# A change to a kernel

A Trainium2 kernel in raw Bass. Each change is traced through the code before it is run; then its result is given, and at the end why.

## The inputs

From the reference program:

~~~python
D_MODEL = 1024
BATCH = 1
SEQ = 1024
DEPTH = 1
MIX_WIDTH = D_MODEL
POOL_WINDOWS = (2, 4, 8, 16)
N_POOL_GROUPS = 4
POOL_WIDTH = D_MODEL // 4
POOL_GROUP = POOL_WIDTH // N_POOL_GROUPS
CONV_WIDTH = D_MODEL // 4
CONV_HEADS = 4
CONV_K = 3
HEAD_DIM = 64
N_Q_HEADS = (D_MODEL // 2) // HEAD_DIM
N_KV_HEADS = 2
GQA_GROUP = N_Q_HEADS // N_KV_HEADS
Q_WIDTH = N_Q_HEADS * HEAD_DIM
KV_WIDTH = N_KV_HEADS * HEAD_DIM
WINDOW = 128
BLOCK = 128
IN_SIZES = (POOL_WIDTH, CONV_WIDTH, CONV_WIDTH, CONV_WIDTH, Q_WIDTH, KV_WIDTH, KV_WIDTH)
IN_WIDTH = POOL_WIDTH + 3 * CONV_WIDTH + Q_WIDTH + 2 * KV_WIDTH
D_FF = 2816
EPS = 1e-6
NEG_INF = -1e30
kernel_name = "hybrid_pool_conv_swa_sink_block"
_drawn_inputs = setup_inputs
def setup_inputs(seed: int = 0) -> dict:
    key = jax.random.key(seed)
    ks = jax.random.split(key, 16)
    f32 = jnp.float32
    def nrm(k, shape, scale):
        return jax.random.normal(k, shape, f32) * scale
    def gain(k, width):
        return 1.0 + 0.1 * jax.random.normal(k, (DEPTH, width), f32)
    return {
        "x": nrm(ks[0], (BATCH, SEQ, D_MODEL), 1.0),
        "norm_mix_pre": gain(ks[1], D_MODEL),
        "w_in": nrm(ks[2], (DEPTH, D_MODEL, IN_WIDTH), D_MODEL ** -0.5),
        "pool_w": nrm(ks[3], (DEPTH, N_POOL_GROUPS, POOL_GROUP, POOL_GROUP), POOL_GROUP ** -0.5),
        "pool_scale": gain(ks[4], POOL_WIDTH),
        "conv_w": nrm(ks[5], (DEPTH, CONV_K, CONV_WIDTH), CONV_K ** -0.5),
        "attn_sinks": nrm(ks[6], (DEPTH, N_Q_HEADS), 0.5),
        "w_o": nrm(ks[7], (DEPTH, MIX_WIDTH, D_MODEL), MIX_WIDTH ** -0.5),
        "norm_mix_post": gain(ks[8], D_MODEL),
        "norm_ffn_pre": gain(ks[9], D_MODEL),
        "ffn_w_up": nrm(ks[10], (DEPTH, D_MODEL, 2 * D_FF), D_MODEL ** -0.5),
        "ffn_conv_w": nrm(ks[11], (DEPTH, CONV_K, 2 * D_FF), CONV_K ** -0.5),
        "ffn_conv_b": nrm(ks[12], (DEPTH, 2 * D_FF), 0.02),
        "ffn_w_down": nrm(ks[13], (DEPTH, D_FF, D_MODEL), D_FF ** -0.5),
        "norm_ffn_post": gain(ks[14], D_MODEL),
    }
def setup_inputs(seed=0):
    import zlib
    import numpy as np
    out = dict(_drawn_inputs(seed))
    spreads = {}
    factors = {'attn_sinks': 8.0, 'ffn_conv_b': 3.532}
    for name, (base, spread) in spreads.items():
        noise = np.random.default_rng([zlib.crc32(name.encode()), seed]).standard_normal(out[name].shape)
        drawn = base * np.exp(spread * noise) if base else spread * noise
        out[name] = __import__('jax').numpy.asarray(drawn.astype(out[name].dtype))
    for name, factor in factors.items():
        out[name] = (out[name] * factor).astype(out[name].dtype)
    return out
~~~

## The kernel

This version passes the check below. Parts that the changes do not touch are left out, as marked.

~~~python
from contextlib import ExitStack
import concourse.bass as bass
import numpy as np
from concourse import mybir
F32 = mybir.dt.float32
F32R = mybir.dt.float32r
U32 = mybir.dt.uint32
ALU = mybir.AluOpType
ACT = mybir.ActivationFunctionType
AX = mybir.AxisListType
P = 128
SEQ = 1024
DM = 1024
KD = DM // P
NT = SEQ // P
HALF = 512
IN_W = 1792
NIN = IN_W // P
DFF = 2816
NF = DFF // P
# ... lines 21 to 23 left out
QK_SCALE = HD ** -0.5
# ... lines 25 to 27 left out
RAW = 4
SPLIT = 2
W_O0 = NIN
UP0 = W_O0 + KD
DOWN0 = UP0 + 2 * NF
IN_ORDER = (12, 13, 8, 9, 10, 11, 0, 1, 4, 6, 2, 5, 7, 3)
UNIT = [(b, kv) for kv in range(2) for b in range(3)]
UNIT += [(b, kv) for b in range(3, NT) for kv in range(2)]
UNITS = len(UNIT)
# ... lines 37 to 43 stand in the diff
                 (3, 0, False), (4, 4, False))
STEPS = 7 * HK
# ... lines 46 to 51 left out
def build(nc, consts, x, norm_mix_pre, w_in, pool_w, pool_scale, conv_w, attn_sinks, w_o,
# ... lines 53 to 58 left out
    s_dram = {i: nc.dram_tensor(f"s{i}_dram", (HK * P, HALF), F32, kind="Internal").ap()
# ... lines 60 to 68 left out
    with ctx:
        def alloc(stack, name, shape, dt=F32):
            return stack.enter_context(nc.sbuf_tensor(name, shape, dt))
        def sem(name):
            return ctx.enter_context(nc.semaphore(name))
# ... lines 74 to 85 left out
        wraw = alloc(ctx, "wraw", [P, RAW, DM])
        whi = alloc(ctx, "whi", [P, SPLIT, DM], F32R)
        wlo = alloc(ctx, "wlo", [P, SPLIT, DM], F32R)
# ... lines 89 to 100 left out
        h2hi = alloc(h2, "h2hi", [P, NT, KD, P], F32R)
        h2lo = alloc(h2, "h2lo", [P, NT, KD, P], F32R)
# ... lines 103 to 151 left out
        r_hi = [alloc(x2_, f"r_hi{i}", [P, 4, 4, P], F32R) for i in range(4)]
        r_lo = [alloc(x2_, f"r_lo{i}", [P, 4, 4, P], F32R) for i in range(4)]
        w2hi = alloc(x2_, "w2hi", [P, 2, DM], F32R)
        w2lo = alloc(x2_, "w2lo", [P, 2, DM], F32R)
        w_sums = alloc(x2_, "w_sums", [P, 4, HALF])
        yg = alloc(x2_, "yg", [P, 2, SEQ])
        yv = alloc(x2_, "yv", [P, 2, SEQ])
# ... lines 159 to 161 left out
        r_full = [alloc(x2a, f"r_full{i}", [P, 4, HALF]) for i in range(4)]
        x2a.close()
        x3_ = ExitStack()
# ... lines 165 to 170 stand in the diff
        def banks(b, n=2):
            return ps[:, b:b + n, :].rearrange("p b c -> p (b c)")
# ... lines 173 to 180 left out
        def conv_tap(j, c):
            at = 4 * NF + 2 + 2 * j + c
            return par_a[:, at:at + 1]
        def ffn_tap(j, f):
            return par_b[:, bass.ds(f, 1)] if j == 2 else par_a[:, bass.ds(2 * NF * j + f, 1)]
        def ffn_bias(f):
            return par_b[:, bass.ds(2 * NF + f, 1)]
# ... lines 188 to 195 left out
        landed = [sem(f"w_landed{i}") for i in range(RAW)]
# ... lines 197 to 202 left out
        w_summed = sem("down_weight_blocks_added")
        down_landed = [sem(f"down_landed{i}") for i in range(RAW)]
# ... lines 205 to 207 left out
        w_split = sem("w_split")
# ... lines 209 to 218 left out
        ht_split = sem("ht_split")
# ... lines 220 to 248 left out
        wo_norm = sem("wo_normed")
        x2_ready = sem("x2_ready")
# ... lines 251 to 256 stand in the diff
        summed = sem("weight_sums_made")
        u_rounded = sem("weight_entries_rounded")
# ... lines 259 to 262 left out
        yg_started = sem("gate_started")
        yv_started = sem("value_started")
        silu_done = sem("silu_done")
        up_freed = sem("up_convolved")
        act_ready = sem("act_ready")
        sum_ready = sem("act_sum_ready")
# ... lines 269 to 284 left out
        def turn_banks(i):
            return (4 + 2 * (i % 2) if i < NT else 2 + 4 * (i % 2)), 2
# ... lines 287 to 293 left out
        def buffer_saved(engine, p):
            engine.wait_ge(act_saved[p % 2], saved(p))
            if p >= HK:
                engine.wait_ge(act_added[p % 2], added(p))
        def sum_saved_of(engine, p):
            if p < HK:
                engine.wait_ge(sum_saved, 48 * (p + 1))
            else:
# ... lines 302 to 322 stand in the diff
        def pair_banks(pair):
            b = 4 * (pair % 2)
            return b, b + 1, b + 2, b + 3
        @block.sync
        def _(sp):
            def buffer_free(n):
                if not isinstance(n, int) or n >= RAW:
                    sp.wait_ge(w_split, n - RAW + 1)
            def load_in(n):
                c = IN_ORDER[n]
                buffer_free(n)
                sp.dma_start(wraw[:, n % RAW, :].rearrange("p (k c) -> p k c", k=KD),
                             w_in_v[:, :, c * P:(c + 1) * P]).then_inc(landed[n % RAW], 16)
            def load_wo(k):
                n = W_O0 + k
                buffer_free(n)
                sp.dma_start(wraw[:, n % RAW, :], w_o[0, k * P:(k + 1) * P, :])\
                  .then_inc(landed[n % RAW], 16)
            def load_up(n, slot, pair, val):
                buffer_free(n)
                sp.dma_start(wraw[:, slot, :].rearrange("p (k c) -> p k c", k=KD),
                             w_up_v[:, :, bass.ds(pair * P + val * DFF, P)])\
                  .then_inc(landed[slot], 16)
            def load_step(s):
                i, k = divmod(s, HK)
                if s < RAW:
                    sp.wait_ge(u_split, 4 * (SEVEN - 2 + s // 2) + 4)
                else:
                    sp.wait_ge(d_split, s - RAW + 1)
# ... lines 352 to 357 left out
                if s == 2 * HK:
# ... lines 359 to 362 left out
                    sp.wait_ge(w_summed, 16 * 4)
                near, far = slice(k * P, (k + 1) * P), slice((HK + k) * P, (HK + k + 1) * P)
                act_src, w_src = {
                    1: (act_dram[near, 0:HALF], w_down[near, 0:HALF]),
                    2: (act_dram[far, 0:HALF], w_down[far, 0:HALF]),
                    3: (act_dram[far, HALF:], s_dram[4][near, :]),
                    4: (r_dram[4][near, :], w_down[far, HALF:]),
                    5: (r_dram[5][near, :], s_dram[1][near, :]),
                    6: (r_dram[6][near, :], s_dram[2][near, :]),
                    7: (r_dram[7][near, :], s_dram[3][near, :])}[DOWN_PRODUCTS[i][0]]
                raw = step_raw(s)
                sp.dma_start(wraw[:, raw, 0:HALF], act_src).then_inc(down_landed[raw], 16)
                sp.dma_start(wraw[:, raw, HALF:], w_src).then_inc(down_landed[raw], 16)
# ... lines 376 to 383 stand in the diff
                                 w_up_v[:, :, p * P + val * DFF:(p + 1) * P + val * DFF])\
                      .then_inc(landed[n % RAW], 16)
            def save_act(p):
                sp.wait_ge(act_ready, p + 1)
                rows, j = slice(p * P, (p + 1) * P), p % 2
                if p < HK:
                    sp.dma_start(act_dram[rows, 0:HALF], yv[:, j, 0:HALF]).then_inc(act_saved[j], 16)
                    sp.dma_start(r_dram[7][rows, :], yv[:, j, HALF:]).then_inc(act_saved[j], 16)
                    sp.wait_ge(sum_ready, p + 1)
                    for i in (5, 6, 4):
                        sp.dma_start(r_dram[i][rows, :], act_sum).then_inc(sum_saved, 16)
                else:
                    sp.dma_start(act_dram[rows, :], yv[:, j, :]).then_inc(act_saved[j], 16)
# ... lines 397 to 413 left out
            sp.dma_start(par_rows[0:4 * NF, 0, :], taps[0:4 * NF, :]).then_inc(params_in, 16)
# ... lines 415 to 430 left out
            for k in range(KD):
                load_wo(k)
            sp.wait_ge(pv_done, UNITS)
            sp.wait_ge(mix_conv, 3)
            sp.wait_ge(pool_out, 2)
# ... lines 436 to 442 stand in the diff
                sp.dma_start(x2_dram[t * P:(t + 1) * P, :], x2b[:, t % 2, :])\
                  .then_inc(x2_saved[t % 2], 16)
                if t < NT - 1:
                    sp.dma_start(xres[:, :], x_d[(t + 1) * P:(t + 2) * P, :])\
                      .then_inc(xres_in, 16)
# ... lines 448 to 454 stand in the diff
            for s in range(RAW):
                load_step(s)
            save_act(NF - 3)
            save_act(NF - 2)
            for s in range(RAW, 2 * RAW):
                load_step(s)
            save_act(NF - 1)
            for s in range(2 * RAW, STEPS):
# ... lines 463 to 483 left out
        def _(pool):
# ... lines 485 to 487 left out
            def root(i, seen):
                pool.wait_ge(squared, seen)
                pool.tensor_scalar(meansq[:, i:i + 1], sumsq[:, i:i + 1], 1.0 / DM, EPS,
                                   ALU.mult, ALU.add).then_inc(ms_ready, 1)
# ... lines 492 to 501 left out
            pool.wait_ge(ht_split, NT)
            for buf in (pool_u, sum_a, sum_b):
                pool.memset(buf[:, 0:PAD], 0.0).then_inc(pads, 1)
            for i, (d, k) in ((1, (1, 0)), (3, (0, 0)), (2, (0, 0)), (4, (0, 1))):
                pool.dma_start(s_dram[i][:, :], w_down_blocks[d, k]).then_inc(w_copied, 16)
            pool.wait_ge(w_copied, 16 * 4)
            pool.dma_start(s_dram[1][:, :], w_down_blocks[1, 1], accum_op=ALU.add)\
                .then_inc(w_summed, 16)
            pool.dma_start(s_dram[3][:, :], w_down_blocks[1, 0], accum_op=ALU.add)\
                .then_inc(w_summed, 16)
            pool.wait_ge(w_summed, 32)
            pool.dma_start(s_dram[2][:, :], s_dram[1][:, :], accum_op=ALU.add,
                           max_dma_last_dim=4 * HALF).then_inc(w_summed, 16)
            for i in range(NT, 3 * NT):
                root(i, i + 1)
            def whole_quarter(i, out):
                hi, lo = (block_of(h, i).rearrange("p t k c -> p t (k c)") for h in (h2hi, h2lo))
                pool.tensor_tensor(r_full[out][:, :, :], hi, lo, ALU.add).then_inc(quartered, 1)
            def sum_weights(q):
                pair = PLAIN + q
                raw = raw_blocks(pair)
                for val in range(2):
                    n = UP0 + 2 * pair + val
                    pool.wait_ge(landed[n % RAW], 16 * (n // RAW + 1))
                if q >= 1:
                    pool.wait_ge(u_split, 4 * q - 1)
                pool.tensor_tensor(w_sums[:, 0:2, :], raw[:, 0:4:3, :],
                                   raw[:, 2:3, :].broadcast_to([P, 2, HALF]), ALU.add)\
                    .then_inc(summed, 1)
                pool.wait_ge(summed, 3 * q + 1)
                pool.tensor_tensor(w_sums[:, 2, :], w_sums[:, 1, :], raw[:, 0, :], ALU.add)\
                    .then_inc(summed, 1)
# ... lines 534 to 548 stand in the diff
                pool.wait_ge(act_ready, p + 1)
                pool.wait_ge(act_saved[k % 2], saved(k))
                pool.wait_ge(sum_saved, 48 * (k + 1))
                for i in (7, 6):
                    pool.dma_start(r_dram[i][rows, :], yv[:, j, HALF:], accum_op=ALU.add)\
                        .then_inc(act_added[j], 16)
                pool.wait_ge(sum_ready, p + 1)
# ... lines 556 to 561 stand in the diff
            add_act(NF - 1)
            for t in range(4):
                root(3 * NT + t, 3 * NT + 1 + t)
            for t in range(4):
                i = 3 * NT + 4 + t
                pool.wait_ge(squared, 3 * NT + 8 + t + 1)
                pool.tensor_tensor(sumsq[:, i:i + 1], half_sums[:, 2 * t:2 * t + 1],
                                   half_sums[:, 2 * t + 1:2 * t + 2], ALU.add)\
                    .then_inc(halves_added, 1)
                pool.wait_ge(halves_added, t + 1)
                pool.tensor_scalar(meansq[:, i:i + 1], sumsq[:, i:i + 1], 1.0 / DM, EPS,
                                   ALU.mult, ALU.add).then_inc(ms_ready, 1)
# ... lines 574 to 577 left out
        def _(act):
            def round_weight(base, q, hi, slot):
                n = base + RAW * q
                act.wait_ge(landed[base % RAW], 16 * (base // RAW + 1 + q))
                act.activation(hi[:, slot, :], wraw[:, base % RAW, :], ACT.Copy)\
                   .then_inc(w_rounded, 1)
            def round_ring(n):
                r = n if n < W_O0 else n - KD
                if r >= SPLIT:
                    act.wait_ge(proj_done, use_of[r - SPLIT] + 1 + (r - SPLIT == NIN - 1))
                round_weight(n, 0, whi, r % SPLIT)
            def square_x(t):
                act.wait_ge(xin_in[t % 3], 16 * (t // 3 + 1))
                if t >= 2:
                    act.wait_ge(turned, t - 1)
                act.activation(hrow_a[:, t % 2, :], xin[:, t % 3, :], ACT.Square,
# ... lines 594 to 599 stand in the diff
            square_x(1)
            round_ring(0)
# ... lines 602 to 604 left out
            round_ring(1)
# ... lines 606 to 622 left out
            act.activation(v_chan, take(1), ACT.Copy).then_inc(v_ready, 1)
# ... lines 624 to 639 left out
            def exps(u):
# ... lines 641 to 643 left out
                for i in range(4):
                    act.activation(prob[:, u % 2, i, :], s_sb[:, u % 2, i, :], ACT.Exp,
                                   bias=small[:, u % 2, 1, i:i + 1], scale=QK_SCALE,
# ... lines 647 to 673 left out
            def start_conv(c):
                act.wait_ge(conv_v, c + 1)
                act.activation(gate_y[:, :], conv_in[:, :], ACT.Copy,
                               scale=conv_tap(2, c)).then_inc(conv_y, 1)
# ... lines 678 to 697 left out
            def round_mix(t):
# ... lines 699 to 701 left out
                act.activation(mhi[t % 2][:, 4:8, :].rearrange("p (v k) c -> p v (k c)", v=2),
                               mix_att[:, t, :, 0:2, :].rearrange("p v k c -> p v (k c)"),
                               ACT.Copy).then_inc(mix_rounded, 1)
# ... lines 705 to 722 left out
            for t in range(NT):
# ... lines 724 to 727 left out
                act.activation(x2b[:, t % 2, :], banks(src), ACT.Square,
# ... lines 729 to 731 left out
                if t >= 1:
                    round_h(NT + t - 1, h2hi)
                act.wait_ge(x2_ready, t + 1)
# ... lines 735 to 769 stand in the diff
                before = 4 * q + i - RING
                if before >= 0:
                    act.wait_ge(seven_done, 7 * (before // 4) + ENTRY_LAST[before % 4])
                elif (4 * q + i) % RING >= 2:
                    act.wait_ge(up_done, 2 * PLAIN)
                if i in (0, 3):
                    n = UP0 + 2 * pair + (i == 3)
                    act.wait_ge(landed[n % RAW], 16 * (n // RAW + 1))
                    raw = raw_blocks(pair)
                    src = raw[:, 0:2, :] if i == 0 else raw[:, 3:4, :]
                else:
                    act.wait_ge(summed, 3 * q + (1 if i == 1 else 3))
                    src = w_sums[:, 0:2, :] if i == 1 else w_sums[:, 2:4, :]
                out = entry(q, i, False)
                act.activation(out[:, 0:1, :] if i == 3 else out, src, ACT.Copy)\
                   .then_inc(u_rounded, 1)
            def keep(q, which):
# ... lines 787 to 795 stand in the diff
                act.activation(out, ps[:, (v0, g1, v0)[which], :], ACT.Copy).then_inc(kept, 1)
            def start_gate(q):
                pair = PLAIN + q
                act.wait_ge(seven_done, 7 * q + 6)
                act.wait_ge(folded, 3 * q + 3)
                act.activation(yg[:, pair % 2, :], banks(4 * (pair % 2)), ACT.Identity,
                               bias=ffn_bias(pair), scale=ffn_tap(2, pair)).then_inc(yg_started, 1)
            def start_value(q):
                pair = PLAIN + q
                act.wait_ge(seven_done, 7 * q + 7)
                act.wait_ge(folded, 3 * q + 3)
                act.activation(yv[:, pair % 2, :], banks(4 * (pair % 2) + 2), ACT.Identity,
                               bias=neg_bias[:, pair:pair + 1], scale=ffn_tap(2, pair + NF))\
                   .then_inc(yv_started, 1)
            def round_step(s):
                i = s // HK
                before = s - DOWN_RING
                if s < 2:
                    act.wait_ge(seven_done, 7 * (SEVEN - 2) + 6 + s)
                elif s < 4:
                    act.wait_ge(seven_done, 7 * (SEVEN - 1) + 2 + s)
                elif s < DOWN_RING:
                    act.wait_ge(seven_done, 7 * SEVEN)
# ... lines 819 to 822 left out
                act.wait_ge(down_landed[step_raw(s)], 32 * (s // RAW + 1))
                hi, raw = step_place(s, False), wraw[:, step_raw(s), :]
                if i == NEGATED:
                    act.activation(hi[:, 0:HALF], raw[:, 0:HALF], ACT.Copy, scale=-1.0)
                    act.activation(hi[:, HALF:], raw[:, HALF:], ACT.Copy).then_inc(d_rounded, 1)
                else:
                    act.activation(hi, raw, ACT.Copy).then_inc(d_rounded, 1)
            def copy_product(i, t):
                out = {0: ffb[:, t, 0:HALF], 1: ffa[:, t, 0:HALF], 3: ffa[:, t, HALF:]}[i]
                act.wait_ge(bank_done, 4 * i + t + 1)
                act.activation(out, ps[:, t, :], ACT.Copy).then_inc(part_copied, 1)
            def square(src, total, seen):
                if seen > 0:
                    act.wait_ge(squared, 3 * NT + seen)
                act.activation(src[1], src[0], ACT.Square, accum_out=total).then_inc(squared, 1)
# ... lines 838 to 862 stand in the diff
                else:
                    for s in range(4):
                        round_step(s)
                start_gate(q)
            start_value(SEVEN - 1)
            start_silu(NF - 1)
# ... lines 869 to 884 left out
        def _(dve):
            steps = [0]
            def finish_step(instruction):
                instruction.then_inc(dve_step, 1)
                steps[0] = steps[0] + 1
                dve.wait_ge(dve_step, steps[0])
            def low_weight(base, q, hi, lo, slot):
                n = base + RAW * q
                dve.wait_ge(w_rounded, n + 1)
                dve.tensor_tensor(lo[:, slot, :], wraw[:, base % RAW, :], hi[:, slot, :],
                                  ALU.subtract).then_inc(w_split, 1)
            def low_ring(n):
                r = n if n < W_O0 else n - KD
                low_weight(n, 0, whi, wlo, r % SPLIT)
            def norm_x(t):
# ... lines 900 to 902 left out
                dve.scalar_tensor_tensor(hrow_a[:, t % 2, :], xin[:, t % 3, :], rstd[:, t:t + 1],
                                         gain_a[:, :], ALU.mult, ALU.mult)\
                   .then_inc(hrow_ready, 1)
            def low_h(i, hi, lo):
                dve.wait_ge(ht_rounded, i + 1)
                flat = "p k c -> p (k c)"
# ... lines 909 to 914 stand in the diff
            low_h(0, hhi, hlo)
            low_h(1, hhi, hlo)
            norm_x(2)
            low_ring(1)
# ... lines 919 to 941 left out
            dve.tensor_copy(par_a[:, :], ps[:, 6, 0:4 * NF + 8]).then_inc(par_ok, 1)
            dve.tensor_copy(par_b[:, :], ps[:, 7, 0:4 * NF]).then_inc(par_ok, 1)
# ... lines 944 to 1082 left out
            def low_mix(t):
                dve.wait_ge(mix_rounded, t + 1)
                dve.tensor_tensor(mlo[t % 2][:, 0:4, :], mix_pc[:, t, :, :],
                                  mhi[t % 2][:, 0:4, :], ALU.subtract)
                parts = [m[t % 2][:, 4:8, :].rearrange("p (v k) c -> p v (k c)", v=2)
                         for m in (mlo, mhi)]
                dve.tensor_tensor(parts[0], mix_att[:, t, :, 0:2, :]
                                  .rearrange("p v k c -> p v (k c)"), parts[1], ALU.subtract)\
                   .then_inc(mix_split, 1)
# ... lines 1092 to 1094 left out
            for c in range(2):
                dve.wait_ge(proj_done, NIN + 1 + c)
                gate_conv(1, banks(0), slice(4 * c, 4 * c + 4))
                if c == 0:
                    low_mix(0)
                    low_wo(0)
                    low_mix(1)
            for k in range(1, KD):
                low_wo(k)
            dve.wait_ge(gains_mix_in, 32)
            for t in range(NT):
                rows = x2b[:, t % 2, :]
                i = NT + 2 * t
# ... lines 1108 to 1125 stand in the diff
                                                   y[:, 1:], ALU.mult, ALU.add))
                dve.scalar_tensor_tensor(y[:, 2:], src[:, :SEQ - 2], ffn_tap(0, f), y[:, 2:],
                                         ALU.mult, ALU.add).then_inc(up_freed, 1)
            def low_step(s):
                dve.wait_ge(d_rounded, s + 1)
                hi, lo, raw = step_place(s, False), step_place(s, True), wraw[:, step_raw(s), :]
                if s // HK == NEGATED:
                    dve.scalar_tensor_tensor(lo[:, 0:HALF], raw[:, 0:HALF], -1.0, hi[:, 0:HALF],
# ... lines 1134 to 1136 left out
                else:
                    dve.tensor_tensor(lo, raw, hi, ALU.subtract).then_inc(d_split, 1)
            def gate_taps(p):
                dve.wait_ge(yg_started, p + 1)
                add_taps(yg[:, p % 2, :], banks(4 * (p % 2)), p)
            def value_taps(p):
                dve.wait_ge(yv_started, p + 1)
                add_taps(yv[:, p % 2, :], banks(4 * (p % 2) + 2), p + NF)
            def gate_value(p, sign):
                dve.wait_ge(up_freed, 2 * p + 2)
                dve.wait_ge(silu_done, p + 1)
                y, g = yv[:, p % 2, :], yg[:, p % 2, :]
                near, far = slice(0, HALF), slice(HALF, SEQ)
                if p < HK:
                    dve.scalar_tensor_tensor(y[:, near], y[:, near], sign, g[:, near],
                                             ALU.mult, ALU.mult)
                    dve.scalar_tensor_tensor(y[:, far], y[:, far], -sign, g[:, far],
                                             ALU.mult, ALU.mult).then_inc(act_ready, 1)
                else:
                    dve.scalar_tensor_tensor(y, y, sign, g, ALU.mult, ALU.mult)\
                       .then_inc(act_ready, 1)
                dve.wait_ge(act_ready, p + 1)
                if p >= 1:
# ... lines 1160 to 1179 stand in the diff
                hi, lo = entry(q, i, False), entry(q, i, True)
                raw = raw_blocks(PLAIN + q)
                if i == 0:
                    src = raw[:, 0:2, :]
# ... lines 1184 to 1190 stand in the diff
                pair = PLAIN + q
                g0, g1, v0, v1 = pair_banks(pair)
                dve.wait_ge(seven_done, 7 * q + 4 + which)
                dve.wait_ge(kept, 3 * q + 1 + which)
# ... lines 1195 to 1227 stand in the diff
                    low_entry(q + 1, 2)
                    fold(q, 1)
                    low_entry(q + 1, 3)
                else:
                    fold(q, 0)
# ... lines 1233 to 1241 left out
            def add_product(i, t):
                left, right = ffb[:, t, 0:HALF], ffb[:, t, HALF:]
                dve.wait_ge(bank_done, 4 * i + t + 1)
                if i == 2:
                    dve.wait_ge(part_copied, t + 1)
                    dve.tensor_tensor(right, ps[:, 4 + t, :], left, ALU.add).then_inc(part_added, 1)
                elif i == 4:
# ... lines 1249 to 1253 left out
                    dve.scalar_tensor_tensor(ps[:, 4 + t, :], right, -1.0, ffa[:, t, HALF:],
                                             ALU.mult, ALU.subtract).then_inc(part_added, 1)
                else:
                    dve.tensor_tensor(left, ps[:, t, :], left, ALU.add).then_inc(part_added, 1)
            def finish_tile(t):
# ... lines 1259 to 1263 left out
                dve.tensor_tensor(ob[:, t, :], ob[:, t, :], x2f[:, t, :], ALU.add).then_inc(final, 1)
# ... lines 1265 to 1289 left out
        def _(pe):
# ... lines 1291 to 1361 left out
            def score(u):
# ... lines 1363 to 1374 left out
                for e in range(2):
                    for g in range(2):
                        at = g * 2 * P + (first - b + 1) * P
# ... lines 1378 to 1418 left out
            for u in range(SLOTS):
# ... lines 1420 to 1424 left out
                if c == 0:
                    set_free(use_of[n])
                    pe.wait_ge(w_split, n + 1)
# ... lines 1428 to 1446 left out
            def first_two_tiles():
                for k in range(KD // 2):
                    pe.wait_ge(w_split, W_O0 + k + 1)
# ... lines 1450 to 1457 left out
                for t in range(2):
                    for k in range(KD // 2, KD):
                        if t == 0:
                            pe.wait_ge(w_split, W_O0 + k + 1)
                        last = out_channels(t, (k,))
                    last.then_inc(wo_done, 1)
            def out_project(t, ks):
                if ks[0] == 0:
                    pe.wait_ge(mix_split, t + 1)
                    pe.wait_ge(wo_norm, t - 1)
                last = out_channels(t, ks)
                if ks[-1] == KD - 1:
                    last.then_inc(wo_done, 1)
            def turn_x2(t):
                if t == 0:
                    pe.wait_ge(conv_v, 2)
                elif t == 1:
# ... lines 1475 to 1485 stand in the diff
                turn_x2(t - 1)
            def up(i, c, ks=range(KD)):
                return channels(2 * (i % 4) + c, i % 2, h2hi, h2lo, half_of(c), ks)
            pe.wait_ge(wo_norm, NT - 1)
            pe.wait_ge(ht_split, NT + 4)
            pe.wait_ge(w_split, UP0 + 1)
# ... lines 1492 to 1509 stand in the diff
                acc = ps[:, bank, :].rearrange("p (t c) -> p t c", t=4)
                for k in range(4):
                    w = slice(k * P, (k + 1) * P)
                    last = product(acc, w_hi[:, half, w], w_lo[:, half, w], hi[:, :, k, :],
                                   lo[:, :, k, :], fresh and k == 0, k == 3, True)
                last.then_inc(seven_done, 1)
# ... lines 1516 to 1533 stand in the diff
                if q == 0:
                    pe.wait_ge(r_split, 4)
                pe.wait_ge(folded, 3 * q + 2)
                seventh(q, 7, 3, 0, r_hi[3], r_lo[3], v0, False)
            def down_free(i, t):
                if i in (0, 2) and t == 0:
                    pe.wait_ge(up_freed, 2 * NF - (i == 0) * 2)
# ... lines 1541 to 1546 left out
            for i, (_, bank, fresh) in enumerate(DOWN_PRODUCTS):
# ... lines 1548 to 1550 left out
                for ks in groups:
                    for t in range(4):
# ... lines 1553 to 1555 left out
                        for k in ks:
# ... lines 1557 to 1559 left out
                            hi, lo = step_place(s, False), step_place(s, True)
# ... lines 1561 to 1569 left out
def shape_constants():
    at = np.arange(P)
# ... lines 1572 to 1592 left out
~~~

## The check

Each version is built for the chip and then run in the instruction-level simulator with its race detector on. The run must end, and the outputs must be finite and agree with the reference within bounds. A version can fail by a data race, a semaphore race, a deadlock, NaN or inf, wrong values, a read of memory that it has not written, or a refusal by the build. The simulator fills memory that was never written with NaN and refuses most reads of bytes that still belong to an earlier tile. The race detector takes semaphore waits and drains, with what follows from them, as order. Queue order serves between TensorE's matmuls and transposes, except in the row-tile case below; on another engine it does not order a compute instruction's write after an earlier compute instruction's read, whatever the distance. It also counts as data races, when nothing orders them, two engines on one PSUM bank and 32-partition quadrant, reads included; two matmuls from different row tiles of one tiling mode into one bank and quadrant; and two Pool instructions in which different Q7 cores both read or both write the same 16 partitions, the cores being counted from each operand's start partition. A wait on an engine's compute instruction covers its earlier compute instructions. Most reads of SBUF or PSUM bytes last written under another tensor's name are refused, padding included.

## Change 1, to the kernel above

~~~diff
--- before.py
+++ after.py
@@ -37,7 +37,7 @@
 SLOT0 = 5
 SLOTS = 2 * (NIN - SLOT0)
 POOL_SLOT = (8, 10)
-PLAIN = 3
+PLAIN = 1
 SEVEN = NF - PLAIN
 HK = NF // 2
 DOWN_PRODUCTS = ((1, 0, True), (2, 0, False), (7, 4, True), (5, 0, True), (6, 0, False),
@@ -165,6 +165,9 @@
         dhi = alloc(x3_, "dhi", [P, 2, DM], F32R)
         dlo = alloc(x3_, "dlo", [P, 2, DM], F32R)
         x3_.close()
+        r_raw = {0: wraw[:, 0:2, :].rearrange("p s (h c) -> p (s h) c", h=2),
+                 2: wraw[:, 2:4, :].rearrange("p s (h c) -> p (s h) c", h=2),
+                 1: r_full[1][:, :, :], 3: r_full[3][:, :, :]}
         act_sum = cst[:, 0:HALF]
         v_chan = pool_d[:, 1, :]
         ps = ctx.enter_context(nc.psum_tensor("ps", [P, 8, HALF], F32))
@@ -251,6 +254,7 @@
         up_done = sem("up_done")
         neg_ready = sem("neg_bias_ready")
         quartered = sem("h2_quarters_added")
+        r_taken = sem("h2_differences_taken_from_psum")
         r_made = sem("h2_differences_made")
         r_rounded = sem("h2_differences_rounded")
         r_split = sem("h2_differences_split")
@@ -302,21 +306,21 @@
                 engine.wait_ge(sum_added, 16 * (p + 1 - HK))
         def step_place(s, lo):
             at = s % DOWN_RING
-            return (((wlo if lo else whi), (w2lo if lo else w2hi), (dlo if lo else dhi))[at // 2])[:, at % 2, :]
+            return (((w2lo if lo else w2hi), (wlo if lo else whi), (dlo if lo else dhi))[at // 2])[:, at % 2, :]
         def step_raw(s):
             return (DOWN0 + s) % RAW
         def block_of(hi, i):
             tiles, ks = ((slice(0, 4), slice(0, 4)), (slice(0, 4), slice(4, 8)),
-                         (slice(4, 8), slice(4, 8)), (slice(4, 8), slice(0, 4)))[i]
+                         (slice(4, 8), slice(4, 8)))[i]
             return hi[:, tiles, ks, :]
         def entry(q, i, lo):
             at = (4 * q + i) % RING
             if at < 2:
                 return (w2lo if lo else w2hi)[:, at, :].rearrange("p (h c) -> p h c", h=2)
             if at < 4:
-                t = 4 + 2 * (at - 2)
-                return (h2lo if lo else h2hi)[:, t:t + 2, 0:4, :].rearrange("p t k c -> p t (k c)")
-            return (wlo if lo else whi)[:, at - 4, :].rearrange("p (h c) -> p h c", h=2)
+                return (wlo if lo else whi)[:, at - 2, :].rearrange("p (h c) -> p h c", h=2)
+            t = 4 + 2 * (at - 4)
+            return (h2lo if lo else h2hi)[:, t:t + 2, 0:4, :].rearrange("p t k c -> p t (k c)")
         def raw_blocks(pair):
             s = (UP0 + 2 * pair) % RAW
             return wraw[:, s:s + 2, :].rearrange("p s (h c) -> p (s h) c", h=2)
@@ -376,8 +380,8 @@
             def load_pair(p):
                 for val in range(2):
                     n = UP0 + 2 * p + val
-                    if p - 2 < PLAIN:
-                        sp.wait_ge(w_split, n - RAW + 1)
+                    if p <= 2:
+                        sp.wait_ge(r_split, p)
                     else:
                         sp.wait_ge(u_split, 4 * (p - 2 - PLAIN) + 4)
                     sp.dma_start(wraw[:, n % RAW, :].rearrange("p (k c) -> p k c", k=KD),
@@ -436,7 +440,7 @@
             sp.dma_start(gain_b[:, :], norm_ffn_pre.broadcast_to([P, DM]))\
               .then_inc(gains_mix_in, 16)
             sp.dma_start(xres[:, :], x_d[0:P, :]).then_inc(xres_in, 16)
-            for n in range(UP0, UP0 + RAW):
+            for n in range(UP0, UP0 + 2):
                 load_up(n, n % RAW, (n - UP0) // 2, (n - UP0) % 2)
             for t in range(NT):
                 sp.wait_ge(x2_ready, t + 1)
@@ -448,7 +452,7 @@
             sp.wait_ge(hrow_ready, 2 * NT)
             sp.dma_start(gain_a[:, :], norm_ffn_post.broadcast_to([P, DM]))\
               .then_inc(gain_out_in, 16)
-            for p in range(2, NF):
+            for p in range(1, NF):
                 load_pair(p)
                 if p >= 3:
                     save_act(p - 3)
@@ -534,15 +538,12 @@
                 pool.wait_ge(summed, 3 * q + 2)
                 pool.tensor_tensor(w_sums[:, 3, :], w_sums[:, 2, :], raw[:, 1, :], ALU.add)\
                     .then_inc(summed, 1)
-            pool.wait_ge(ht_split, 2 * NT)
             pool.wait_ge(wo_done, NT)
             for q in x2_saved:
                 pool.wait_ge(q, 16 * NT // 2)
-            for i, out in ((0, 0), (3, 2), (2, 1), (1, 3)):
-                whole_quarter(i, out)
-            pool.wait_ge(w_summed, 48)
-            pool.dma_start(s_dram[4][:, :], s_dram[2][:, :], accum_op=ALU.add,
-                           max_dma_last_dim=4 * HALF).then_inc(w_summed, 16)
+            whole_quarter(1, 3)
+            pool.wait_ge(ht_split, 2 * NT)
+            whole_quarter(2, 1)
             def add_act(p):
                 k, j = p - HK, p % 2
                 rows = slice(k * P, (k + 1) * P)
@@ -556,6 +557,10 @@
                 pool.dma_start(r_dram[4][rows, :], act_sum, accum_op=ALU.add).then_inc(sum_added, 16)
             for q in range(SEVEN):
                 sum_weights(q)
+                if q == 5:
+                    pool.wait_ge(w_summed, 48)
+                    pool.dma_start(s_dram[4][:, :], s_dram[2][:, :], accum_op=ALU.add,
+                                   max_dma_last_dim=4 * HALF).then_inc(w_summed, 16)
                 if PLAIN + q - 2 >= HK:
                     add_act(PLAIN + q - 2)
             add_act(NF - 2)
@@ -594,6 +599,12 @@
                                accum_out=sumsq[:, t:t + 1]).then_inc(squared, 1)
             def round_h(i, hi):
                 act.wait_ge(turned, i + 1)
+                if NT <= i < NT + 4:
+                    act.wait_ge(w_split, W_O0 + KD)
+                    act.activation(r_raw[0][:, i - NT, :], ps[:, turn_banks(i)[0], :], ACT.Copy)
+                elif i >= NT + 4:
+                    act.wait_ge(w_split, UP0 + 2)
+                    act.activation(r_raw[2][:, i - NT - 4, :], ps[:, turn_banks(i)[0], :], ACT.Copy)
                 act.activation(hi[:, i % NT, :, :].rearrange("p k c -> p (k c)"),
                                banks(*turn_banks(i)), ACT.Copy).then_inc(ht_rounded, 1)
             square_x(0)
@@ -735,35 +746,28 @@
                 act.activation(hrow_c[:, :], x2b[:, t % 2, :], ACT.Square,
                                accum_out=sumsq[:, NT + 2 * t + 1:NT + 2 * t + 2])\
                    .then_inc(squared, 1)
-                if t in (4, 5):
-                    round_ring(UP0 + t - 4)
+                if t in (3, 4):
+                    round_ring(UP0 + t - 3)
             round_h(2 * NT - 1, h2hi)
-            def plain_step(p):
-                j = p % 2
-                act.wait_ge(up_done, 2 * p + 1)
-                if p + 1 < PLAIN:
-                    round_weight(UP0 + 2 * p + 2, 0, whi, 0)
-                if p >= 2:
-                    act.wait_ge(act_ready, p - 1)
-                act.activation(yg[:, j, :], banks(4 * j), ACT.Identity, bias=ffn_bias(p),
-                               scale=ffn_tap(2, p)).then_inc(yg_started, 1)
-                act.wait_ge(up_done, 2 * p + 2)
-                if p + 1 < PLAIN:
-                    round_weight(UP0 + 2 * p + 3, 0, whi, 1)
-                if p >= 2:
-                    buffer_saved(act, p - 2)
-                    act.wait_ge(sum_ready, p - 1)
-                act.activation(yv[:, j, :], banks(4 * j + 2), ACT.Identity,
-                               bias=ffn_bias(p + NF), scale=ffn_tap(2, p + NF))\
-                   .then_inc(yv_started, 1)
-                start_silu(p)
+            def start_plain(p, val):
+                act.wait_ge(up_done, 2 * p + val + 1)
+                if val == 0:
+                    act.activation(yg[:, p % 2, :], banks(4 * (p % 2)), ACT.Identity,
+                                   bias=ffn_bias(p), scale=ffn_tap(2, p)).then_inc(yg_started, 1)
+                else:
+                    act.activation(yv[:, p % 2, :], banks(4 * (p % 2) + 2), ACT.Identity,
+                                   bias=ffn_bias(p + NF), scale=ffn_tap(2, p + NF))\
+                       .then_inc(yv_started, 1)
             def start_silu(p):
                 act.wait_ge(up_freed, 2 * p + 1)
                 act.activation(yg[:, p % 2, :], yg[:, p % 2, :], ACT.Silu).then_inc(silu_done, 1)
             def round_difference(i):
-                act.wait_ge(r_made, i + 1)
+                if i in (0, 2):
+                    act.wait_ge(r_taken, 4)
+                else:
+                    act.wait_ge(r_made, 1 + i // 2)
                 act.activation(r_hi[i][:, :, :, :].rearrange("p t k c -> p (t k c)"),
-                               r_full[i][:, :, :].rearrange("p t c -> p (t c)"),
+                               r_raw[i].rearrange("p t c -> p (t c)"),
                                ACT.Copy).then_inc(r_rounded, 1)
             def round_entry(q, i):
                 pair = PLAIN + q
@@ -787,9 +791,9 @@
                 pair = PLAIN + q
                 g0, g1, v0, v1 = pair_banks(pair)
                 act.wait_ge(seven_done, 7 * q + which + 1)
-                if which == 0:
+                if which == 0 and pair >= 2:
                     act.wait_ge(act_ready, pair - 1)
-                if which == 2:
+                if which == 2 and pair >= 2:
                     buffer_saved(act, pair - 2)
                     act.wait_ge(sum_ready, pair - 1)
                 out = (yg[:, pair % 2, 0:HALF], yg[:, pair % 2, HALF:], yv[:, pair % 2, 0:HALF])[which]
@@ -838,25 +842,28 @@
             for q in x2_saved:
                 act.wait_ge(q, 16 * NT // 2)
             act.wait_ge(neg_ready, 1)
-            plain_step(0)
-            plain_step(1)
             round_difference(0)
+            round_difference(2)
+            start_plain(0, 0)
             round_entry(0, 0)
-            round_entry(0, 1)
             round_difference(1)
-            plain_step(2)
-            round_difference(2)
-            round_entry(0, 2)
-            round_entry(0, 3)
+            for i in range(1, 4):
+                round_entry(0, i)
             round_difference(3)
+            keep(0, 0)
+            start_plain(0, 1)
+            keep(0, 1)
+            keep(0, 2)
+            start_silu(0)
             for q in range(SEVEN):
                 if q >= 1:
                     start_value(q - 1)
                     start_silu(PLAIN + q - 1)
                 if q + 1 < SEVEN:
                     round_entry(q + 1, 0)
-                for which in range(3):
-                    keep(q, which)
+                if q >= 1:
+                    for which in range(3):
+                        keep(q, which)
                 if q + 1 < SEVEN:
                     for i in range(1, 4):
                         round_entry(q + 1, i)
@@ -909,6 +916,12 @@
                 dve.tensor_tensor(lo[:, i % NT, :, :].rearrange(flat), banks(*turn_banks(i)),
                                   hi[:, i % NT, :, :].rearrange(flat), ALU.subtract)\
                    .then_inc(ht_split, 1)
+                if i >= NT + 4:
+                    t, b = i - NT - 4, turn_banks(i)[0]
+                    dve.tensor_tensor(r_raw[0][:, t, :], r_raw[0][:, t, :], ps[:, b, :],
+                                      ALU.subtract)
+                    dve.tensor_tensor(r_raw[2][:, t, :], ps[:, b + 1, :], r_raw[2][:, t, :],
+                                      ALU.subtract).then_inc(r_taken, 1)
             norm_x(0)
             norm_x(1)
             low_ring(0)
@@ -1108,18 +1121,20 @@
                 dve.wait_ge(rstd_ready, i + 1)
                 dve.scalar_tensor_tensor(rows, banks(wo_bank(t)), rstd[:, i:i + 1], gain_a[:, :],
                                          ALU.mult, ALU.mult).then_inc(wo_norm, 1)
+                if t == 0:
+                    low_mix(2)
                 dve.wait_ge(wo_norm, t + 1)
                 dve.wait_ge(xres_in, 16 * (t + 1))
                 dve.tensor_tensor(rows, rows, xres[:, :], ALU.add).then_inc(x2_ready, 1)
-                if t + 2 < NT:
+                if 0 < t < NT - 2:
                     low_mix(t + 2)
                 if t >= 1:
                     low_h(NT + t - 1, h2hi, h2lo)
                 dve.wait_ge(rstd_ready, i + 2)
                 dve.scalar_tensor_tensor(hrow_c[:, :], rows, rstd[:, i + 1:i + 2], gain_b[:, :],
                                          ALU.mult, ALU.mult).then_inc(hrow_ready, 1)
-                if t in (4, 5):
-                    low_ring(UP0 + t - 4)
+                if t in (3, 4):
+                    low_ring(UP0 + t - 3)
             low_h(2 * NT - 1, h2hi, h2lo)
             def add_taps(y, src, f):
                 finish_step(dve.scalar_tensor_tensor(y[:, 1:], src[:, :SEQ - 1], ffn_tap(1, f),
@@ -1160,20 +1175,11 @@
                     sum_saved_of(dve, p - 1)
                 dve.tensor_tensor(act_sum, y[:, far], y[:, near],
                                   ALU.add if p < HK else ALU.subtract).then_inc(sum_ready, 1)
-            def plain_step(p):
-                if p + 1 < PLAIN:
-                    low_weight(UP0 + 2 * p + 2, 0, whi, wlo, 0)
-                gate_taps(p)
-                if p + 1 < PLAIN:
-                    low_weight(UP0 + 2 * p + 3, 0, whi, wlo, 1)
-                value_taps(p)
-                gate_value(p, 1.0)
-            def made(i):
-                return r_full[i][:, :, :]
             def low_difference(i):
-                dve.wait_ge(r_rounded, i + 1)
-                dve.tensor_tensor(r_lo[i][:, :, :, :].rearrange("p t k c -> p t (k c)"), made(i),
-                                  r_hi[i][:, :, :, :].rearrange("p t k c -> p t (k c)"),
+                dve.wait_ge(r_rounded, {0: 1, 2: 2, 1: 3, 3: 4}[i])
+                dve.tensor_tensor(r_lo[i][:, :, :, :].rearrange("p t k c -> p (t k c)"),
+                                  r_raw[i].rearrange("p t c -> p (t c)"),
+                                  r_hi[i][:, :, :, :].rearrange("p t k c -> p (t k c)"),
                                   ALU.subtract).then_inc(r_split, 1)
             def low_entry(q, i):
                 dve.wait_ge(u_rounded, 4 * q + i + 1)
@@ -1184,7 +1190,7 @@
                 elif i == 3:
                     src, hi, lo = raw[:, 3:4, :], hi[:, 0:1, :], lo[:, 0:1, :]
                 else:
-                    dve.wait_ge(summed, 3 * q + 3)
+                    dve.wait_ge(summed, 3 * q + (1 if i == 1 else 3))
                     src = w_sums[:, 2 * i - 2:2 * i, :]
                 dve.tensor_tensor(lo, src, hi, ALU.subtract).then_inc(u_split, 1)
             def fold(q, which):
@@ -1195,33 +1201,33 @@
                 part = (yg[:, pair % 2, 0:HALF], yg[:, pair % 2, HALF:], yv[:, pair % 2, 0:HALF])[which]
                 dve.tensor_tensor(ps[:, (g0, v1, g1)[which], :], ps[:, (g0, v0, g1)[which], :], part,
                                   ALU.add).then_inc(folded, 1)
-            plain_step(0)
+            low_difference(0)
+            low_difference(2)
             dve.wait_ge(quartered, 2)
-            dve.tensor_tensor(made(0), made(0), made(2), ALU.subtract).then_inc(r_made, 1)
-            plain_step(1)
+            dve.scalar_tensor_tensor(r_raw[1], r_raw[0], -1.0, r_raw[1], ALU.mult, ALU.subtract)\
+               .then_inc(r_made, 1)
             dve.wait_ge(r_made, 1)
-            dve.wait_ge(quartered, 3)
-            finish_step(dve.tensor_tensor(made(2), made(1), made(2), ALU.subtract))
-            dve.scalar_tensor_tensor(made(1), made(0), -1.0, made(1), ALU.mult, ALU.subtract)\
+            dve.scalar_tensor_tensor(r_raw[3], r_raw[1], -1.0, r_raw[3], ALU.mult, ALU.subtract)\
                .then_inc(r_made, 1)
-            low_difference(0)
             low_entry(0, 0)
+            low_difference(1)
             low_entry(0, 1)
-            dve.wait_ge(r_made, 2)
-            dve.wait_ge(quartered, 4)
-            dve.scalar_tensor_tensor(made(3), made(1), -1.0, made(3), ALU.mult, ALU.subtract)\
-               .then_inc(r_made, 2)
-            low_difference(1)
-            plain_step(2)
-            low_difference(2)
             low_entry(0, 2)
             low_entry(0, 3)
             low_difference(3)
+            gate_taps(0)
+            value_taps(0)
+            gate_value(0, 1.0)
             for q in range(SEVEN):
                 if q >= 1:
                     value_taps(PLAIN + q - 1)
                     gate_value(PLAIN + q - 1, -1.0)
-                if q + 1 < SEVEN:
+                if q == 0:
+                    fold(q, 0)
+                    fold(q, 1)
+                    for i in range(4):
+                        low_entry(q + 1, i)
+                elif q + 1 < SEVEN:
                     low_entry(q + 1, 0)
                     low_entry(q + 1, 1)
                     fold(q, 0)
@@ -1475,11 +1481,13 @@
                     pe.wait_ge(pv_out, UNITS)
                 else:
                     pe.wait_ge(ht_split, NT + t - 1)
+                if t >= 6:
+                    pe.wait_ge(r_taken, t - 5)
                 turn(NT + t, hrow_c[:, :])
             first_two_tiles()
-            out_project(2, range(0, 3))
+            out_project(2, range(0, 4))
             turn_x2(0)
-            out_project(2, range(3, KD))
+            out_project(2, range(4, KD))
             turn_x2(1)
             for t in range(3, NT):
                 out_project(t, range(KD))
@@ -1492,18 +1500,13 @@
             up(0, 0)
             pe.wait_ge(ht_split, 2 * NT - 1)
             pe.wait_ge(w_split, UP0 + 2)
+            pe.wait_ge(r_taken, 3)
             up(1, 0, range(0, 2))
             turn_x2(NT - 1)
             up(1, 0, range(2, KD))
             pe.wait_ge(ht_split, 2 * NT)
             up(0, 1).then_inc(up_done, 1)
             up(1, 1).then_inc(up_done, 1)
-            for i in range(2, 2 * PLAIN):
-                pe.wait_ge(w_split, UP0 + i + 1)
-                if i >= 4:
-                    pe.wait_ge(up_freed, i - 3)
-                up(i, 0)
-                up(i, 1).then_inc(up_done, 1)
             def seventh(q, s, i, half, hi, lo, bank, fresh):
                 pe.wait_ge(u_split, 4 * q + i + 1)
                 w_hi, w_lo = entry(q, i, False), entry(q, i, True)
@@ -1516,18 +1519,19 @@
             for q in range(SEVEN):
                 pair = PLAIN + q
                 g0, g1, v0, v1 = pair_banks(pair)
-                pe.wait_ge(up_freed, 2 * pair - 2)
+                if q == 0:
+                    pe.wait_ge(r_taken, 4)
+                else:
+                    pe.wait_ge(up_freed, 2 * pair - 2)
                 seventh(q, 1, 0, 0, block_of(h2hi, 0), block_of(h2lo, 0), v0, True)
                 if q == 0:
                     pe.wait_ge(r_split, 1)
                 seventh(q, 2, 1, 1, r_hi[0], r_lo[0], g1, True)
                 if q == 0:
-                    pe.wait_ge(r_split, 2)
+                    pe.wait_ge(r_split, 3)
                 pe.wait_ge(kept, 3 * q + 1)
                 seventh(q, 3, 2, 0, r_hi[1], r_lo[1], v0, False)
                 seventh(q, 4, 0, 1, block_of(h2hi, 1), block_of(h2lo, 1), g0, True)
-                if q == 0:
-                    pe.wait_ge(r_split, 3)
                 pe.wait_ge(kept, 3 * q + 3)
                 seventh(q, 5, 1, 0, r_hi[2], r_lo[2], v0, False)
                 seventh(q, 6, 2, 1, block_of(h2hi, 2), block_of(h2lo, 2), g1, False)
~~~

### Trace

1. Hunks in order.
- `PLAIN` goes 3→1, so `SEVEN` = 21.
- `r_raw` is new: 0 is wraw slots 0-1, 2 is wraw slots 2-3, and 1 and 3 are `r_full[1]` and `r_full[3]`.
- Semaphore `r_taken` is new.
- `step_place` and `entry` reorder their rings; `block_of` loses item 3.
- `load_pair` waits on `r_split` for p of 1 and 2. The first loads shrink to two, and the pair loop starts at 1.
- Pool makes only quarters 1 and 2. The `s_dram[4]` accumulate moves to q == 5.
- `round_h` copies PSUM into `r_raw[0]` and `r_raw[2]`, and `low_h` subtracts there.
- `round_ring` and `low_ring` move to t 3 and 4, and `plain_step` is split on ACT.
- `round_difference`, `low_difference`, `keep`, the DVE order, and PE waits on `r_taken` and `r_split` change.

2. Slot arithmetic. `NIN` = 1792/128 = 14, `W_O0` = 14, and `UP0` = 14 + 8 = 22. With `RAW` = 4, weights 20 and 21 (w_o 6 and 7) sit in slots 0 and 1. Pair 0 is n = 22, 23 in slots 2, 3. Pair 1 is n = 24, 25 in slots 0, 1. Pair 2 is n = 26, 27 in slots 2, 3.

3. Does `round_h` overwrite live weights? For i = 8..11, `act.wait_ge(w_split, W_O0 + KD)` is w_split ≥ 22, so n = 20 and 21 have been split and slots 0-1 are dead. For i = 12..15, `act.wait_ge(w_split, UP0 + 2)` is ≥ 24, so slots 2-3 are dead. Weights 22 and 23 are rounded at t = 3 and 4, while `round_h(12)` is reached at t = 5, so the wait can be met. These writes close.

4. PSUM reads in `low_h`. For i = 12 to 15, the bank starts from `turn_banks` are 2, 6, 2, 6. The added subtractions read them after `ht_split` was incremented, so that count no longer protects the banks. Turn 14 uses 2-3 and waits `r_taken` ≥ 1 (i = 12). Turn 15 uses 6-7 and waits ≥ 2 (i = 13). `up(1, 0)` writes bank 2 after `r_taken` ≥ 3, and the `seventh` calls wait for 4. The ACT copies precede the `ht_rounded` increment for which DVE waits. The banks close, and the extra operands are one PSUM and one SBUF input, which is legal.

5. Differences. DVE leaves `r_raw[0]` as near minus far for k 0:4, and `r_raw[2]` as far minus the saved k 0:4 half. ACT rounds both after `r_taken` ≥ 4. `r_rounded` counts 1, 2, 3, 4 for i = 0, 2, 1, 3, and `low_difference` uses that map. PE asks for `r_split` ≥ 1 for r0, ≥ 3 for r1 (and r2), and ≥ 4 for r3. That matches the order 0, 2, 1, 3.

6. Who else reads `r_raw[0]`? After both low differences DVE issues `dve.wait_ge(quartered, 2)` and then `dve.scalar_tensor_tensor(r_raw[1], r_raw[0], -1.0, r_raw[1], ...)`. This is a third read of wraw slots 0-1, and it comes after `r_split` has reached 2. The next one reads only `r_raw[1]` and `r_raw[3]`.

7. When may slots 0-1 be refilled? For p = 1 in `load_pair`, n = 24 and 25, and the only wait is `sp.wait_ge(r_split, p)`, i.e. `r_split` ≥ 1. That count comes from `low_difference(0)` alone. The two DMAs then write `wraw[:, 0]` and `wraw[:, 1]` while DVE still has `low_difference(2)`, the Pool wait and the read of step 6 ahead of it.

8. Could something else order the two? Before the loop SP waits on `hrow_ready` ≥ 16 and starts `gain_a`. Those belong to the last x2 tile, before any difference. SP never waits on `r_made`. In the other direction, DVE waits for `quartered` ≥ 2, from Pool's `whole_quarter(1, 3)` and `whole_quarter(2, 1)`. Both precede `sum_weights(0)`, the first Pool wait on `landed` of 24 and 25. So the read is ordered neither before nor after the DMA write. Pair 2 waits for `r_split` ≥ 2 and fills slots 2-3, whose last reader is `low_difference(2)`; that one is sound.

9. How wide is the window? The read follows a 2048-element DVE subtraction, about 2.3 µs by the Trainium skill's VectorE timing, plus any remaining Pool wait. The skill's DMA page gives a fixed cost near 2 µs, so the load may even land first and corrupt the third and fourth differences. The detector needs only the missing order.

10. Does a deadlock come before that? ACT runs `round_difference(0)`, `round_difference(2)`, `start_plain(0, 0)` and `round_entry(0, 0)`, then waits for `r_made` ≥ 1. DVE reaches `r_made` from `r_rounded` 2 and `quartered` 2 without needing later ACT work. `keep(0, 0)` needs seven_done 1, from u_split 1. Seventh 3 needs `r_split` 3, u_split 3 and kept 1, and seventh 4 needs none of DVE's folds. `keep(0, 2)` needs seven_done 3, and `start_silu(0)` needs up_freed 1 from `gate_taps(0)`. DVE's `gate_value(0)` then gets silu_done 1, and `fold(0, 0)` and `fold(0, 1)` follow. PE's seventh 7 waits for folded 2. Nothing circles.

11. Remaining places. The quarter add of Pool over h2 block 2 waits for `ht_split` 16. Block 1 (tiles 0-3) relies on `wo_done` NT and on `x2_saved` at its full count for every tile; the saves follow `x2_ready` of tile 7, issued on DVE after `low_h` of the early tiles, so it holds. Entry slots 4-5 overwrite h2 tiles 4-7, k 0:4, whose plain readers end at up_done 2, for which `up_done, 2 * PLAIN` waits. The moved `s_dram[4]` accumulate still precedes step 22's wait for `w_summed` 64.

12. Weighing. The certain fault is the refill of wraw slots 0-1 by pair 1, gated on `r_split` ≥ 1, against DVE's later read of `r_raw[0]` for difference 1. It is unordered on every schedule, and no hang or refusal found stands before it. Wrong values could follow from the same hole, but the race detector should report first. The forecast is a data race.

Verdict before the run: it fails with a data race (chance of passing: 4 in 100).

### Result

The version failed with a data race.

~~~text
RaceCondition: Single-core race (core 0)
WRITE(wraw) without proper synchronization with prior op READ(wraw) which is DVE instruction #283, but this WRITE is only synchronized with DVE instructions through #281. The current op is SDMA packets on HWDGE queue of SP (qSPDynamicHW) engines 0,1,2,3,4,5,6,7,8,9,10,11,12,13,14,15 (#59 on engine 0).
Prior Instruction I-2928 : DVE TensorScalarPtr wait:S[h2_quarters_added]>=2 out=[dt.float32@r_full1_set:[[2048, 128], [1, 2048]]] in=[dt.float32@wraw_set:[[4096, 128], [1, 2048]], -1, dt.float32@r_full1_set:[[2048, 128], [1, 2048]]] op0=AluOpType.mult reverse0=False op1=AluOpType.subtract reverse1=False apply_transpose=False is_tensor_scalar_addr=False is_scalar_tensor_tensor=True is_tensor_tensor_scan=False negate_second_output=False  update:S[h2_differences_made]++1
Current Instruction I-150 :  SP DMACopy wait:S[h2_differences_split]>=1 out=[dt.float32@wraw_set:[[4096, 128], [128, 8], [1, 128]]] in=[dt.float32@in_ffn_w_up_set+128:[[5632, 128], [720896, 8], [1, 128]]] queue=qSPDynamicHW mode=Copy oob_is_err=True cce_op=AluOpType.bypass single_packet=False ant_dge_precooked=True  update:S[w_landed0]+=16
~~~

## Trying a fix

Steps 6 to 8 found this: `I-2928`, DVE #283, is the third read of `r_raw[0]`, and SP's `I-150` refills the slots after `h2_differences_split` >= 1, ordered only through DVE #281. Pair 1 needs `r_made` >= 1, that read's own increment; pair 2 may keep `r_split` >= 2.

~~~diff
--- before.py
+++ after.py
@@ -381,6 +381,8 @@
                 for val in range(2):
                     n = UP0 + 2 * p + val
-                    if p <= 2:
-                        sp.wait_ge(r_split, p)
+                    if p == 1:
+                        sp.wait_ge(r_made, 1)
+                    elif p == 2:
+                        sp.wait_ge(r_split, 2)
                     else:
                         sp.wait_ge(u_split, 4 * (p - 2 - PLAIN) + 4)
~~~

The first `r_made` increment rides on the last read of `r_raw[0]` and also covers both low differences and the ACT reads before them. That instruction needs `r_rounded` 2 and `quartered` 2, neither of which needs pair 1, so the later load closes no circle. Both increments of `r_made` come from DVE in order. What remains is a fault later in the run that this race hid, likely small after recounting the rings and banks. Chance of passing: 85 in 100.

The patched version passed the check.

The run confirms that `r_made` ≥ 1 supplies the missing order and that the check finds no second fault behind the race; the patched version was not run on a chip. It cures the fault. It gives up the overlap of pair 1's load with `low_difference(2)` and with the making of difference 1, which the shared slots demand while DVE keeps this order. Pair 2's gate needed no mending: `r_split` ≥ 2 covers `low_difference(2)`, the last reader of slots 2-3.

## Why change 1 failed

The deciding rule comes from the race check: a DMA is ordered after another engine's compute read only where its issuing queue has waited for a count that this read, or a later compute instruction or drain of that engine, raises, or for one that follows from these through other waits and drains.

In the first kernel the differences lived in `r_full`, so `wraw` had no such late reader, and `w_split` covered the plain weights.

On a chip. A chip is exposed too: the load can land before or during the read and spoil differences 1 and 3 (not run).

The trace in hindsight. The forecast was right. Step 7 decided it, with steps 6 and 8, and the message confirms the pair.

A false statement: step 8 says of the last tile's `hrow_ready` "before any difference". `low_h(12)` to `low_h(14)` run at t = 5 to 7, ahead of the `hrow_ready` increment of t = 7, so three of the four `r_taken` increments precede it. `low_h(15)`, the rounding and the making of differences 1 and 3 follow. The finding stands.

The patched version's pass lets step 4 (PSUM banks) and step 11 stand in the simulator, since the patch leaves the lines they rest on. It also bears out step 10 (no cycle): the order on ACT, DVE, Pool and PE is unchanged, and SP's wait for pair 1 became stricter, yet the run ends. Step 9's possible corruption was not run.

To carry over. When scratch data is placed in a load ring's slots, list every reader of each slot, derived computations included, and check that the refill's wait covers, directly or through other waits, the last one on each engine, not the one that looks final by its semaphore name.
